# A change to a kernel

A Trainium2 kernel in Tile. Each change is traced through the code before it is run; then its result is given, and at the end why.

## The inputs

From the reference program:

~~~python
D_MODEL = 1024
BATCH = 1
SEQ = 1024
DEPTH = 1
N_META = 16
BLOCK = 128
HEAD_DIM = 64
ROPE_THETA = 10000.0
EPS = 1e-6
NEG_INF = -1e30
SA_HEADS = 8
SA_KV_HEADS = 1
TOPK_MAX = 256
IDX_HEADS = 4
IDX_DIM = 64
SW_HEADS = 8
SW_KV_HEADS = 2
WINDOW = 128
D_FF = 2816
IN_SIZES = (
    SA_HEADS * HEAD_DIM,
    SA_KV_HEADS * HEAD_DIM,
    SA_KV_HEADS * HEAD_DIM,
    IDX_HEADS * IDX_DIM,
    IDX_DIM,
    IDX_HEADS,
    SW_HEADS * HEAD_DIM,
    SW_KV_HEADS * HEAD_DIM,
    SW_KV_HEADS * HEAD_DIM,
    D_MODEL,
    D_MODEL,
)
IN_WIDTH = int(sum(IN_SIZES))
IN_SPLITS = tuple(int(v) for v in np.cumsum(IN_SIZES)[:-1])
kernel_name = "hybrid_dsa_swa_sink_macaron_meta"
_drawn_inputs = setup_inputs
def setup_inputs(seed: int = 0) -> dict:
    key = jax.random.key(seed)
    ks = jax.random.split(key, 20)
    f32 = jnp.float32
    nrm = lambda k, shape, fan_in: jax.random.normal(k, shape, f32) * (fan_in ** -0.5)
    gain = lambda k, shape: 1.0 + 0.01 * jax.random.normal(k, shape, f32)
    L = DEPTH
    return {
        "x": jax.random.normal(ks[0], (BATCH, SEQ, D_MODEL), f32),
        "meta_tokens": jax.random.normal(ks[1], (N_META, D_MODEL), f32),
        "norm_ffn1": gain(ks[2], (L, D_MODEL)),
        "w_ffn1_gate": nrm(ks[3], (L, D_MODEL, D_FF), D_MODEL),
        "w_ffn1_up": nrm(ks[4], (L, D_MODEL, D_FF), D_MODEL),
        "w_ffn1_down": nrm(ks[5], (L, D_FF, D_MODEL), D_FF),
        "norm_mix": gain(ks[6], (L, D_MODEL)),
        "w_in": nrm(ks[7], (L, D_MODEL, IN_WIDTH), D_MODEL),
        "sinks": 0.5 * jax.random.normal(ks[8], (L, SW_HEADS), f32),
        "w_branch_sparse": nrm(ks[9], (L, SA_HEADS * HEAD_DIM, D_MODEL), SA_HEADS * HEAD_DIM),
        "w_branch_swa": nrm(ks[10], (L, SW_HEADS * HEAD_DIM, D_MODEL), SW_HEADS * HEAD_DIM),
        "w_out": nrm(ks[11], (L, D_MODEL, D_MODEL), D_MODEL),
        "norm_ffn2": gain(ks[12], (L, D_MODEL)),
        "w_ffn2_gate": nrm(ks[13], (L, D_MODEL, D_FF), D_MODEL),
        "w_ffn2_up": nrm(ks[14], (L, D_MODEL, D_FF), D_MODEL),
        "w_ffn2_down": nrm(ks[15], (L, D_FF, D_MODEL), D_FF),
        "norm_final": gain(ks[16], (D_MODEL,)),
    }
def setup_inputs(seed=0):
    import zlib
    import numpy as np
    out = dict(_drawn_inputs(seed))
    spreads = {}
    factors = {'norm_ffn1': 8.0, 'norm_mix': 8.0, 'sinks': 8.0, 'norm_ffn2': 8.0, 'norm_final': 5.712}
    for name, (base, spread) in spreads.items():
        noise = np.random.default_rng([zlib.crc32(name.encode()), seed]).standard_normal(out[name].shape)
        drawn = base * np.exp(spread * noise) if base else spread * noise
        out[name] = __import__('jax').numpy.asarray(drawn.astype(out[name].dtype))
    for name, factor in factors.items():
        out[name] = (out[name] * factor).astype(out[name].dtype)
    return out
~~~

## The kernel

This version passes the check below. Parts that the changes do not touch are left out, as marked.

~~~python
from contextlib import ExitStack
import numpy as np
import concourse.bass as bass
import concourse.tile as tile
from concourse import mybir
from concourse._compat import with_exitstack
F16 = mybir.dt.float16
F32 = mybir.dt.float32
I32 = mybir.dt.int32
U16 = mybir.dt.uint16
AF = mybir.ActivationFunctionType
ALU = mybir.AluOpType
P = 128
D = 1024
KD = D // P
SEQ = 1024
META = 16
T = META + SEQ
DFF = 2816
NF = DFF // P
NB = SEQ // P
HD = 64
TOPK = 256
ORDERED = {mybir.EngineType.PE, mybir.EngineType.DVE, mybir.EngineType.Activation, mybir.EngineType.Pool}
NEG = -1e30
MARK = -3e38
EPS = 1e-6
WS = 256.0
HS = 0.25
HW = (528, 512)
HS0 = (0, 528, 1040)
SUB_ALL = (((0, 272), (272, 528)), ((0, 512),))
SUB_TOK = (((0, 512),), ((0, 512),))
F_GROUPS = ((0, 6), (6, 12), (12, 18), (18, 22))
def blocks_of(subs):
    out = []
    for c0, c1 in subs:
        if (c1 - c0) % P:
            out.append((c0, c0 + META))
            c0 += META
        while c0 < c1:
            out.append((c0, c0 + P))
            c0 += P
    return out
@with_exitstack
def layer_kernel(ctx: ExitStack, tc: tile.TileContext, xT, gains, wgu1, wd1, win, wvi, wbs, wbw, wout,
                 wgu2, wd2, sinks, rope, m_swa0, m_swa, m_sp0, eye, out):
    nc = tc.nc
    cst = ctx.enter_context(tc.tile_pool(name="cst", bufs=1))
    big = ctx.enter_context(tc.tile_pool(name="big", bufs=1))
    dram = ctx.enter_context(tc.tile_pool(name="dram", bufs=1, space=bass.MemoryType.DRAM))
    ph = {}
    def open_phase(name):
        ph["stack"] = ExitStack()
        ph["sb"] = ph["stack"].enter_context(tc.tile_pool(name="sb" + name, bufs=1))
        ph["ps"] = ph["stack"].enter_context(
            tc.tile_pool(name="ps" + name, bufs=1, space=bass.MemoryType.PSUM))
        ph["mix"] = name == "mix"
    def close_phase():
        ph["stack"].close()
    def hp(shape, dt, name):
        return big.tile(shape, dt, tag="hp", name=name, bufs=36)
    def ntmp(name):
        return big.tile([P, 528], F32, tag="nt", name=name, bufs=2)
    def tmp(shape, dt, name):
        return ph["sb"].tile(shape, dt, tag="t", name=name, bufs=6)
    def atmp(shape, dt, name):
        return ph["sb"].tile(shape, dt, tag="ta", name=name, bufs=2)
    def mcst(shape, dt, name, bufs=1):
        return ph["sb"].tile(shape, dt, tag=name, name=name, bufs=bufs)
    def mmps(name):
        return ph["ps"].tile([P, 512], F32, tag="mm", name=name, bufs=3)
    def qkps(name):
        return ph["ps"].tile([P, 512], F32, tag="qk", name=name, bufs=2)
    def trps(name):
        if not ph["mix"]:
            return ph["ps"].tile([P, ph["S"], 512], F32, tag="w", name=name, bufs=8 // ph["S"])[:, 0, :]
        return ph["ps"].tile([P, 512], F32, tag="tr", name=name, bufs=2)
    def small(w, name):
        pool = cst if name.startswith("n_") else ph["sb"]
        return pool.tile([P, w], F32, tag=name, name=name, bufs=2)
    def ptile(name):
        return ph["sb"].tile([P, T], F32, tag="P", name=name, bufs=3)
    open_phase("ffn1")
    ph["S"] = 2
    h = [[hp([P, HW[x]], F32, "h") for _ in range(KD)] for x in range(2)]
    def load_h(x):
        for k in range(KD):
            nc.sync.dma_start(h[x][k], xT[k][:, HS0[x]:HS0[x + 1]])
    load_h(0)
    ident = cst.tile([P, P], F32, name="ident")
    nc.sync.dma_start(ident, eye)
    g_all = cst.tile([P, 4, KD], F32, name="g_all")
    nc.sync.dma_start(g_all, gains)
    ones = cst.tile([P, 1], F32, name="ones")
    nc.vector.memset(ones, 1.0)
    def load_raw(src, n):
        st = big.tile([P, 1024], F32, tag="wst", name="wst", bufs=2)
        nc.sync.dma_start(st[:, :n], src)
        return st
    def split_w(sp, st, n):
        nc.scalar.activation(sp[:, 0, :n], st[:, :n], AF.Copy, scale=WS)
        nc.vector.scalar_tensor_tensor(sp[:, 1, :n], st[:, :n], WS, sp[:, 0, :n],
                                       op0=ALU.mult, op1=ALU.subtract)
    def wsp_tile():
        return big.tile([P, 2, 1024], F16, tag="wsp", name="wsp", bufs=4)
    def load_w(src, n, st=None):
        if st is None:
            st = load_raw(src, n)
        sp = wsp_tile()
        split_w(sp, st, n)
        return sp
    def mm3(ps, w, wcols, xt, xcols, start, stop):
        nc.tensor.matmul(ps, w[:, 0, wcols], xt[:, 0, xcols], start=start, stop=False)
        nc.tensor.matmul(ps, w[:, 0, wcols], xt[:, 1, xcols], start=False, stop=False)
        nc.tensor.matmul(ps, w[:, 1, wcols], xt[:, 0, xcols], start=False, stop=stop)
    def proj(ps, w, u, c0, c1):
        nk = len(u)
        for k in range(nk):
            mm3(ps, w, slice(k * P, (k + 1) * P), u[k], slice(c0, c1), k == 0, k == nk - 1)
    def square_into(k, hk, acc):
        w = hk.shape[1]
        if k == 0:
            nc.scalar.activation(acc[:, :w], hk, AF.Square)
        else:
            sq = ntmp("sq")
            nc.scalar.activation(sq[:, :w], hk, AF.Square)
            nc.vector.tensor_add(acc[:, :w], acc[:, :w], sq[:, :w])
    def new_acc():
        return big.tile([P, 528], F32, tag="acc", name="acc", bufs=2)
    def norm_stats(acc, subs):
        bl = blocks_of(subs)
        nb = len(bl)
        ps = trps("nsum")
        for j, (b0, _) in enumerate(bl):
            nc.tensor.matmul(ps[:, j:j + 1], acc[:, b0:b0 + P], ones, start=True, stop=True)
        a = small(8, "n_a")
        nc.vector.tensor_scalar(a[:, :nb], ps[:, :nb], 1.0 / D, EPS, op0=ALU.mult, op1=ALU.add)
        r = small(8, "n_r")
        nc.scalar.activation(r[:, :nb], a[:, :nb], AF.Sqrt)
        nc.vector.reciprocal(r[:, :nb], r[:, :nb])
        e = small(8, "n_e")
        nc.vector.tensor_mul(e[:, :nb], r[:, :nb], r[:, :nb])
        nc.vector.tensor_mul(e[:, :nb], e[:, :nb], a[:, :nb])
        nc.vector.tensor_scalar(e[:, :nb], e[:, :nb], -0.5, 1.5, op0=ALU.mult, op1=ALU.add)
        nc.vector.tensor_mul(r[:, :nb], r[:, :nb], e[:, :nb])
        return r
    def norm_bcast(r, subs):
        bl = blocks_of(subs)
        res = []
        for s0, s1 in subs:
            ps = trps("nbc")
            for j, (b0, b1) in enumerate(bl):
                if s0 <= b0 < s1:
                    nc.tensor.matmul(ps[:, b0 - s0:b1 - s0], r[:, j:j + 1].to_broadcast([P, P]),
                                     ident[:, :b1 - b0], start=True, stop=True)
            res.append((s0, s1, ps))
        return res
    def fpage(shape, dt, name):
        return ph["sb"].tile(shape, dt, tag="fp", name=name, bufs=27)
    def ftmp(name):
        return ph["sb"].tile([P, 528], F32, tag="ft", name=name, bufs=6)
    def fbtmp(name):
        return ph["sb"].tile([P, 528], F32, tag="fb", name=name, bufs=5)
    def wide(name):
        return ph["ps"].tile([P, ph["S"], 512], F32, tag="w", name=name, bufs=8 // ph["S"])
    def norm_u(r, hs, gi, subs, keep=False, saved=None):
        width = hs[0].shape[1]
        u = [hp([P, 2, width], F16, "u") for _ in range(KD)]
        rb = hp([P, width], F32, "rb") if keep else None
        for s0, s1, ps in norm_bcast(r, subs):
            w = s1 - s0
            for k in (range(KD) if saved is None else (0, 4, 1, 5, 2, 6, 3, 7)):
                if saved is not None and k % 4 < 2:
                    t = saved[k] = ftmp("un")
                else:
                    t = ntmp("un")
                nc.vector.scalar_tensor_tensor(t[:, :w], hs[k][:, s0:s1], g_all[:, gi, k:k + 1], ps[:, :w],
                                               op0=ALU.mult, op1=ALU.mult)
                nc.scalar.activation(u[k][:, 0, s0:s1], t[:, :w], AF.Copy)
                nc.vector.tensor_sub(u[k][:, 1, s0:s1], t[:, :w], u[k][:, 0, s0:s1])
            if keep:
                nc.scalar.activation(rb[:, s0:s1], ps[:, :w], AF.Copy)
        return (u, rb) if keep else u
    def ffn(u, rb, hs, gi, wgu, wd, other_half, passes, saved):
        S = ph["S"]
        wa = hs[0][0].shape[1] // S
        wb = 512 // S
        va = lambda t: t[:, :S * wa].rearrange("p (s w) -> p s w", s=S)
        vb = lambda t: t[:, :512].rearrange("p (s w) -> p s w", s=S)
        def split_x(dst, src):
            nc.scalar.activation(dst[:, 0, :], src, AF.Copy)
            nc.vector.tensor_sub(dst[:, 1, :], src, dst[:, 0, :])
        def new_hid(x):
            made[0] += 1
            shape = [P, 2, hs[x][0].shape[1]]
            if made[0] <= 11:
                return fpage(shape, F16, "hid")
            if made[0] <= 19:
                return hp(shape, F16, "hid")
            return big.tile(shape, F16, tag="nt", name="hid", bufs=2)
        made = [0]
        def halves_of(x):
            if x == 0:
                return [(s, s * wa, (s + 1) * wa) for s in range(S)]
            return [(0, 0, 512)]
        def plain(ps, w, tiles, x):
            for s, c0, c1 in halves_of(x):
                proj(ps[:, s, :c1 - c0], w, tiles, c0, c1)
        def pview(ps, x):
            return ps[:, :, :wa] if x == 0 else ps[:, 0:1, :512]
        def tview(t, x):
            return va(t) if x == 0 else t[:, None, :512]
        t_blocks = []
        def plain_pair(f):
            ws = [load_w(wgu[2 * f + i], 1024, raws.pop(0) if raws else None) for i in range(4)]
            vals = [None] * 4
            for x in range(2):
                if x == 1:
                    weights[0] = wide_weights(*jobs[0][1:3])
                    fetch(1)
                    t_blocks.extend(make_t())
                for i in range(2):
                    pg = wide("pg")
                    plain(pg, ws[2 * i], u[x], x)
                    s = fbtmp("silu")
                    nc.scalar.activation(tview(s, x), pview(pg, x), AF.Silu, scale=1.0 / WS)
                    if (x, i) == (0, 1):
                        other_half()
                    pu = wide("pu")
                    plain(pu, ws[2 * i + 1], u[x], x)
                    nc.vector.scalar_tensor_tensor(tview(s, x), pview(pu, x), HS / WS, tview(s, x),
                                                   op0=ALU.mult, op1=ALU.mult)
                    vals[2 * i + x] = s
            return vals
        def combine(a1, b1, a2, b2, t1):
            nc.gpsimd.tensor_sub(vb(t1), vb(b1), va(a1)[:, :, :wb])
            nc.gpsimd.tensor_sub(vb(b1), vb(b2), vb(b1))
            nc.gpsimd.tensor_sub(va(a1)[:, :, :wb], vb(b2), vb(t1))
            nc.gpsimd.tensor_sub(va(a2), va(a2), va(a1))
            return t1, a1, b1, a2
        WT = (512, S * wa, 512, S * wa)
        def make_t():
            res = [[], [], [], []]
            def gained(t, x, k):
                n = hs[x][k].shape[1]
                nc.vector.scalar_tensor_tensor(t[:, :n], hs[x][k], g_all[:, gi, k:k + 1], rb[x],
                                               op0=ALU.mult, op1=ALU.mult)
                return t
# ... lines 250 to 258 left out
                for lst, t, n in zip(res, combine(*tiles, ftmp("t1")), WT):
# ... lines 260 to 263 left out
        def product(ps, w, off, tiles, stride, n, start, stop):
            nk = len(tiles)
            for k in range(nk):
                wc = slice(off + k * P, off + (k + 1) * P)
                for j, (a, y) in enumerate(((0, 0), (0, 1), (1, 0))):
                    for s in range(S):
                        nc.tensor.matmul(ps[:, s, :n], w[:, a, wc], tiles[k][:, y, s * stride:s * stride + n],
                                         start=start and k == 0 and j == 0, stop=stop and k == nk - 1 and j == 2,
                                         skip_group_check=True)
        def sums(s1, s2, s3, s4, a11, a12, a21, a22):
            nc.vector.tensor_add(s1, a21, a22)
            nc.vector.tensor_sub(s2, s1, a11)
            nc.vector.tensor_sub(s3, a11, a21)
            nc.vector.tensor_sub(s4, a12, s2)
        def parts_of(x1, x2, x3, x4, n):
            return (x1, 0), (x1, n), (x2, 0), (x2, n), (x3, 0), (x3, n), (x4, 0)
        def high(sp, st, n):
            nc.scalar.activation(sp[:, 0, :n], st[:, :n], AF.Copy, scale=WS)
        def low(sp, st, n):
            nc.vector.scalar_tensor_tensor(sp[:, 1, :n], st[:, :n], WS, sp[:, 0, :n],
                                           op0=ALU.mult, op1=ALU.subtract)
        def sum_tiles():
            return [ph["sb"].tile([P, 1024], F32, tag="wS", name=n_, bufs=2) for n_ in ("sa", "sb")]
        def late_tiles():
            return (ph["sb"].tile([P, 2, 1024], F16, tag="ws", name="x3", bufs=2),
                    ph["sb"].tile([P, 2, 512], F16, tag="w4", name="x4", bufs=2))
# ... lines 290 to 303 left out
        weights, fetched = {}, {}
        def fetch(i):
            if i < len(jobs):
                n = 2 * jobs[i][3]
                fetched[i] = [load_raw(src, n) for src in jobs[i][1:3]]
# ... lines 309 to 336 left out
        def pump(t):
            while todo and t > 0:
                cost, step = todo.pop(0)
                step()
                t -= cost
        def drain():
            pump(1e9)
        def fast(weights, blocks, order):
            a11, a12, s2, s3, s1, s4, a22 = weights
            b11, b21, b22, t1, t2, t3, t4 = blocks
            what = {"p1": ("pa", a11, b11, wa, wa, True), "p6": ("pb", s2, t2, wa, wa, True),
                    "p7": ("pc", s3, t3, wb, wb, True), "p5": ("pd", s1, t1, wb, wb, True),
                    "c11": ("pa", a12, b21, wa, wa, False), "p74": ("pc", a22, t4, wa, wa, False),
                    "p53": ("pd", s4, b22, wb, wb, False)}
            banks = {}
            share = sum(c for c, _ in todo) / len(order)
            for name in order:
                bank, w, tiles, stride, n, start = what[name]
                if bank not in banks:
                    banks[bank] = wide(bank)
                ps = banks[bank]
                product(ps, *w, tiles, stride, n, start, True)
                pump(share)
                yield name, ps[:, :, :n]
            drain()
        UP = ("p1", "p6", "p7", "p5", "c11", "p74", "p53")
        DOWN = ("p1", "p7", "p5", "p6", "c11", "p74", "p53")
        turn = [0]
        def joint(blocks, order):
            i = turn[0]
            turn[0] += 1
            own = prepare(i + 1)
            todo.extend(own[:7] + tail[:4] + own[7:10] + tail[4:] + own[10:])
            tail.clear()
            return fast(weights.pop(i), blocks, order)
        def half_products(m, blocks, first, done):
            make = fbtmp if m else ftmp
            for what, ps in joint(blocks, UP):
# ... lines 375 to 381 left out
                elif what == "p7":
                    c22 = make("c22")
                    nc.vector.tensor_add(vb(c22), ps, va(base)[:, :, :wb])
                elif what == "p5":
                    nc.vector.tensor_add(vb(c22), ps, vb(c22))
                    done(3, c22, vb(c22))
                elif what == "p74":
                    c21 = make("c21")
                    nc.vector.tensor_add(va(c21), ps, va(base))
                    done(2, c21, va(c21))
                else:
                    c12 = va(base)[:, :, :wb]
                    nc.vector.tensor_add(c12, ps, c12)
                    done(1, base, c12)
        def gate_part(blocks):
            gates = [None] * 4
            def first(ps):
                t = ftmp("g11")
                nc.scalar.activation(va(t), ps, AF.Silu, scale=1.0 / WS)
                gates[0] = (t, va(t))
            def done(i, t, v):
                if i == 1:
                    c = ftmp("g12")
                    nc.scalar.activation(vb(c), v, AF.Silu, scale=1.0 / WS)
                    gates[1] = (c, vb(c))
                else:
                    nc.scalar.activation(v, v, AF.Silu, scale=1.0 / WS)
                    gates[i] = (t, v)
            half_products(0, blocks, first, done)
            return gates
        def up_part(blocks, gates):
            def done(i, v):
                g = gates[i][1]
                nc.vector.scalar_tensor_tensor(g, v, HS / WS, g, op0=ALU.mult, op1=ALU.mult)
            half_products(1, blocks, lambda ps: done(0, ps), lambda i, t, v: done(i, v))
            return [g[0] for g in gates]
        def add_down(d, x, ps, w, src=None):
            hv = va(hs[0][d])[:, :, :w] if x == 0 else vb(hs[1][d])
            nc.vector.scalar_tensor_tensor(hv, ps, DS, hv, op0=ALU.mult, op1=ALU.add)
        DS = 0.5 / (HS * WS)
        def fast_down(d, blocks):
            for what, ps in joint(blocks, DOWN):
                if what == "p1":
                    base = fbtmp("base")
                    nc.scalar.activation(va(base), ps, AF.Copy, scale=DS)
                elif what == "p6":
                    nc.vector.scalar_tensor_tensor(va(base), ps, DS, va(base), op0=ALU.mult, op1=ALU.add)
                    nc.gpsimd.tensor_add(vb(hs[1][d + 1]), vb(hs[1][d + 1]), va(base)[:, :, :wb])
                else:
                    e, x, w = {"c11": (d, 0, wa), "p7": (d + 1, 1, wb), "p5": (d + 1, 1, wb),
                               "p74": (d + 1, 0, wa), "p53": (d, 1, wb)}[what]
                    add_down(e, x, ps, w)
                    if what == "p74":
                        nc.gpsimd.tensor_add(va(hs[0][e]), va(hs[0][e]), va(base))
                    elif what == "p53":
                        nc.gpsimd.tensor_add(vb(hs[1][e]), vb(hs[1][e]), va(base)[:, :, :wb])
        jobs = []
        for f0, f1 in F_GROUPS:
# ... lines 440 to 445 left out
            if f1 < NF:
                for d in range(0, KD, 2):
                    o = 2 * f0 * P
                    jobs.append(("d", wd[d // 2][:, o:o + 2 * n], wd[d // 2][:, o + 2 * n:o + 4 * n], n))
        def split_later(lst, t, x, when=None):
            dst = new_hid(x)
            lst.append(dst)
            n = dst.shape[2]
            when = todo if when is None else when
            when.append((0, lambda: nc.scalar.activation(dst[:, 0, :], t[:, :n], AF.Copy)))
            when.append((0.7, lambda: nc.vector.tensor_sub(dst[:, 1, :], t[:, :n], dst[:, 0, :])))
        vals = plain_pair(0)
        blocks = (u[0][:4], u[0][4:], u[1][4:]) + tuple(t_blocks)
        with tc.manual_schedule(engines=ORDERED):
            for f0, f1 in F_GROUPS:
                last = f1 == NF
                made[0] = 0
                hid = []
                down = [[] for _ in range(7)]
                for f in range(f0, f1, 2):
                    if f:
                        vals = up_part(blocks, gates)
                    for i, c in enumerate((vals[0], vals[2], vals[3])):
                        split_later(down[i], c, i // 2)
                    if last:
# ... lines 471 to 475 left out
                    else:
                        spare = (ftmp if f == 0 else fbtmp)("t1")
                        quads = vals
                        todo.append((0, lambda: combine(*quads, spare)))
                        for i, t in ((0, spare), (2, vals[1]), (1, vals[0]), (3, vals[2])):
                            split_later(down[3 + i], t, i % 2 ^ 1, tail)
                    if f < NF - 2:
                        gates = gate_part(blocks)
                if not last:
                    for d in range(0, KD, 2):
                        fast_down(d, down)
        ready = None
        for x, subs, done in passes:
            c0, c1 = subs[0][0], subs[-1][1]
            full = c1 - c0 == hs[x][0].shape[1]
            acc = new_acc()
            for d in range(KD):
                nd = (f1 - f0) * P
                w = load_w(wd[d // 2][:, 2 * f0 * P + d % 2 * nd:2 * f0 * P + (d % 2 + 1) * nd], nd)
# ... lines 495 to 501 left out
                nc.vector.scalar_tensor_tensor(hv, pv, DS, hv, op0=ALU.mult, op1=ALU.add)
                square_into(d, hs[x][d][:, c0:c1], acc[:, c0:])
                if d == 0:
                    warm = small(1, "n_warm")
                    nc.scalar.activation(warm, acc[:, c0:c0 + 1], AF.Sqrt)
                if ready and d == 0:
                    r = norm_stats(*ready[:2])
                if ready and d == 1:
                    ready[2](r)
            ready = acc, subs, done
        return acc
    u1, rb1 = [], []
    def ffn1_norm(x):
        acc = new_acc() if x == 0 else acc_b
        for k in range(KD if x == 0 else 0):
            square_into(k, h[x][k], acc)
        u, rb = norm_u(norm_stats(acc, SUB_ALL[x]), h[x], 0, SUB_ALL[x], keep=True, saved=saved1 if x else None)
        u1.append(u)
        rb1.append(rb)
    saved1 = {}
    raws = [load_raw(wgu1[i], 1024) for i in range(2)]
    load_h(1)
    ffn1_norm(0)
    acc_b = new_acc()
    for k in range(KD):
        sq = acc_b if k == 0 else ftmp("sq")
        nc.gpsimd.tensor_mul(sq[:, :512], h[1][k], h[1][k])
        if k:
            nc.gpsimd.tensor_add(acc_b[:, :512], acc_b[:, :512], sq[:, :512])
    u2 = []
    hsp = dram.tile([KD, P, T], F32, name="hspill")
    def mix_norm(x, r):
        u2.append(norm_u(r, h[x], 1, SUB_ALL[x]))
        for k in range(KD):
            nc.sync.dma_start(hsp[k][:, HS0[x]:HS0[x + 1]], h[x][k])
    acc = ffn(u1, rb1, h, 0, wgu1, wd1, lambda: ffn1_norm(1),
              ((0, SUB_ALL[0], lambda r: mix_norm(0, r)), (1, SUB_ALL[1], None)), saved1)
    close_phase()
    open_phase("mix")
    cos, sin = [], []
    for lst, i in ((cos, 0), (sin, 1)):
        for x in range(2):
            t = hp([P, HW[x]], F32, "cs")
            nc.sync.dma_start(t, rope[i][:, HS0[x]:HS0[x + 1]])
            lst.append(t)
    msk0 = mcst([P, META + P], F32, "msk0")
    nc.sync.dma_start(msk0, m_swa0)
    msk1 = mcst([P, 2 * P], F32, "msk1")
    nc.sync.dma_start(msk1, m_swa)
# ... lines 551 to 559 left out
        for c0, c1 in subs:
# ... lines 561 to 574 left out
    def stack_q(ys, qt):
        scr = dram.tile([2, 2, P, 512], F16, tag="qscr", name="qscr", bufs=3)
        for half in range(2):
            nc.sync.dma_start(scr[:, half].rearrange("l r t -> r l t"), ys[half][:, :, :512])
        rows = scr.rearrange("l h (p j) t -> (l h p) j t", j=4)
        for i in range(2):
            nc.sync.dma_start(qt[i], rows[:, 2 * i:2 * i + 2, :])
    def stack_k(ys, kts, w):
        scr = dram.tile([2, P, 2, w], F16, tag=f"kscr{w}", name="kscr")
        for half in range(2):
            nc.sync.dma_start(scr[half], ys[half][:, :, :w])
        rows = scr.rearrange("h (p j) l t -> (h p) j l t", j=4)
        for j in range(4):
            for dup in range(2):
                nc.sync.dma_start(kts[j][64 * dup:64 * dup + 64, :, :w], rows[:, j])
    def q_half(w1, w2, x):
        qt = [hp([P, 2, 512], F16, "q") for _ in range(2)]
        c0 = META if x == 0 else 0
        stack_q(rope_split(w1, w2, x, ((c0, c0 + 512),)), qt)
        return qt
    kt = [[hp([P, 2, HW[x]], F16, "k") for _ in range(4)] for x in range(2)]
    qi, qs, qa = [], [], []
    VW = 196
# ... lines 598 to 600 left out
    def k_half(x):
        w1, w2 = load_w(win[0], 1024), load_w(win[1], 1024)
        stack_k(rope_split(w1, w2, x, SUB_ALL[x]), kt[x], HW[x])
    def q_groups(xs, first, n):
        res = [[] for _ in xs]
        for g in range(n):
            w1 = load_w(win[first + 2 * g], 1024)
            w2 = load_w(win[first + 2 * g + 1], 1024)
            for lst, x in zip(res, xs):
                lst.append(q_half(w1, w2, x))
        return res
# ... lines 612 to 632 left out
    def by_drop(b):
        return P * (b + 1) + META - TOPK < TOPK
    def v_meta(col_of):
        vm = mcst([P, 2, 512], F16, "vm")
        nc.gpsimd.memset(vm, 0.0)
        for hh in range(8):
            o = col_of(hh)
            nc.sync.dma_start(vm[16 * hh:16 * hh + 16, :, 64 * hh:64 * hh + 64], vt[0:16, :, 0, o:o + 64])
        return vm
    def pieces(w):
        n = -(-w // 512)
        step = -(-w // (n * 16)) * 16
        return [(c, min(w, c + step)) for c in range(0, w, step)]
    def qk(ps, qs, hh, b, head, c0, c1):
        lhs = qs[b // 4][hh // 4][(hh % 4) // 2][:, hh % 2, (b % 4) * P:(b % 4 + 1) * P]
        for x in range(2):
            s0, s1 = max(c0, HS0[x]), min(c1, HS0[x + 1])
            if s0 < s1:
                for hl in range(2):
                    nc.tensor.matmul(ps[:, s0 - c0:s1 - c0], lhs, kt[x][head][:, hl, s0 - HS0[x]:s1 - HS0[x]],
                                     start=hl == 0, stop=hl == 1)
    KA, KI, KS = 0, 1, 2
    sc = {}
    def score(b):
        w = META + P * (b + 1)
        raw = ph["sb"].tile([P, w], F32, tag=f"sc{b}", name=f"sc{b}")
        view = raw[:, ::-1] if by_drop(b) else raw
        wq = wn if by_drop(b) else wi
        for c0, c1 in pieces(w):
# ... lines 662 to 675 left out
    def by_max(b):
        w = META + P * (b + 1)
        raw, view = sc[b]
        drop = by_drop(b)
        for r in range((w - TOPK if drop else TOPK) // 8):
            m8 = small(8, f"m8_{b}")
            nc.vector.max(m8, raw)
            nc.vector.match_replace(out=raw, in_to_replace=m8, in_values=raw, imm_value=MARK)
        nc.vector.tensor_scalar(raw, raw, -2e38, NEG, op0=ALU.is_lt if drop else ALU.is_gt, op1=ALU.mult)
        if w - TOPK < P:
            nc.vector.tensor_add(view[:, w - P:], view[:, w - P:], sp0[:, META:])
    def search(bs):
        n = len(bs)
        nm = f"s{bs[0]}"
        def st(name, dt=I32, bufs=1):
            return mcst([P, n], dt, nm + name, bufs)
# ... lines 692 to 694 left out
        def accept(bias):
            s = st("S", F32, 2)
            for j, b in enumerate(bs):
                w = META + P * (b + 1)
                junk = ph["sb"].tile([P, T], F16, tag="jk", name="jk", bufs=1)
                nc.scalar.activation(junk[:, :w], sc[b][0], AF.Sign, bias=bias[:, j:j + 1],
                                     accum_out=s[:, j:j + 1])
            d = st("d", bufs=2)
            nc.vector.tensor_tensor(out=d, in0=s, in1=thr, op=ALU.is_ge)
            return d
# ... lines 705 to 720 left out
        for j, b in enumerate(bs):
            w = META + P * (b + 1)
            junk = ph["sb"].tile([P, T], F16, tag="jk", name="jk", bufs=1)
# ... lines 724 to 726 left out
        half = key.bitcast(U16).rearrange("p (n t) -> p n t", t=2)
        low, carry = st("low", F32), st("car", F32)
        nc.vector.tensor_tensor(out=low, in0=half[:, :, 0], in1=cnt, op=ALU.add)
        nc.vector.tensor_scalar(carry, low, 65536.0, None, op0=ALU.is_ge)
# ... lines 731 to 735 left out
    def select(b, kth):
        w = META + P * (b + 1)
        raw = sc[b][0]
        gt = ph["sb"].tile([P, T], F16, tag="jk", name="gt", bufs=1)[:, :w]
        eq = ph["sb"].tile([P, T], F16, tag="eq", name="eq", bufs=1)[:, :w]
# ... lines 741 to 749 left out
        nc.vector.tensor_scalar(raw, eq, -1.0, -NEG, op0=ALU.add, op1=ALU.mult)
    def transposed(srcs, pt, base):
        for i in range(0, len(srcs), 4):
            part = srcs[i:i + 4]
            n = len(part) * P
            ps = trps("ptr")
            for j, s in enumerate(part):
                nc.tensor.transpose(ps[:, j * P:(j + 1) * P], s, ident)
            o = (base + i) * P
            nc.scalar.activation(pt[:, 0, o:o + n], ps[:, :n], AF.Copy)
            nc.vector.tensor_sub(pt[:, 1, o:o + n], ps[:, :n], pt[:, 0, o:o + n])
    def mm_pv(ps, pt, po, v, start, stop=False):
        for n, (a, c) in enumerate(((0, 0), (1, 0), (0, 1))):
            nc.tensor.matmul(ps, pt[:, a, po:po + P], v[c], start=start and n == 0, stop=stop and n == 2,
                             skip_group_check=True)
    def finish(pv, rec, oT, b):
        o = atmp([P, 8, HD], F32, "o")
        nc.vector.tensor_mul(o, pv.rearrange("p (h d) -> p h d", h=8), rec[:, :, None].to_broadcast([P, 8, HD]))
        of = o.rearrange("p h d -> p (h d)")
        ps = trps("otr")
        for c in range(4):
            nc.tensor.transpose(ps[:, c * P:(c + 1) * P], of[:, c * P:(c + 1) * P], ident)
        q0 = (b % 4) * P
        psv = ps.rearrange("p (c q) -> p c q", c=4)
        nc.scalar.activation(oT[:, 0, :, q0:q0 + P], psv, AF.Copy)
        nc.vector.tensor_sub(oT[:, 1, :, q0:q0 + P], psv, oT[:, 0, :, q0:q0 + P])
    def pttile(name):
        return ph["sb"].tile([P, 2, 1024], F16, tag="PT", name=name, bufs=2)
    def swa_block(b, qs, oT):
        c0 = 0 if b == 0 else META + P * (b - 1)
        c1 = META + P * (b + 1)
# ... lines 781 to 806 left out
        pv = ph["ps"].tile([P, 512], F32, tag="pv", name="pv_s", bufs=1)
        first = True
# ... lines 809 to 828 left out
    def meta_pv(pv, pm, vm):
        pmt = mcst([P, 2, P], F16, "pmt")
        transposed([pm.rearrange("p h m -> p (h m)")], pmt, 0)
        mm_pv(pv, pmt, 0, (vm[:, 0, :], vm[:, 1, :]), False, stop=True)
    def sparse_block(b, qa, oT):
# ... lines 834 to 839 left out
        pv = ph["ps"].tile([P, 512], F32, tag="pv", name="pv_b", bufs=1)
# ... lines 841 to 864 left out
    def new_oT():
        return ph["sb"].tile([P, 2, 4, 512], F16, tag="oT", name="oT", bufs=3)
    def gated(x, gw, bw, oT):
        pg = mmps("p_gate")
        c0 = META if x == 0 else 0
        proj(pg, gw, u2[x], c0, c0 + 512)
        gt = tmp([P, 528], F32, "gt")
        nc.scalar.activation(gt[:, :512], pg, AF.Tanh, scale=0.5 / WS)
        pb = mmps("p_br")
        for c in range(4):
            for n, (a, y) in enumerate(((0, 0), (0, 1), (1, 0))):
                nc.tensor.matmul(pb, bw[:, a, c * P:(c + 1) * P], oT[:, y, c, :],
                                 start=c == 0 and n == 0, stop=c == 3 and n == 2)
        return gt, pb
# ... lines 879 to 897 left out
    def swa_merge(d):
        gw, bw = load_w(win[12 + d], 1024), load_w(wbw[d], 512)
        for x in range(2):
            mg = hp([P, 512], F32, "mg")
            gt, pb = gated(x, gw, bw, oT_w[x])
            nc.vector.scalar_tensor_tensor(mg, gt[:, :512], 1.0, pb, op0=ALU.add, op1=ALU.mult)
            merged[x].append(mg)
# ... lines 905 to 928 left out
    h2, u3, rb3, saved2 = [], [], [], {}
    def ffn2_norm(x, acc):
        u, rb = norm_u(norm_stats(acc, SUB_TOK[x]), h2[x], 2, SUB_TOK[x], keep=True, saved=saved2 if x else None)
        u3.append(u)
        rb3.append(rb)
# ... lines 934 to 948 left out
        acc = new_acc()
        c0 = META if x == 0 else HS0[1]
# ... lines 951 to 963 left out
    def write_out(x, c0, c1, r):
        (s0, s1, ps), = norm_bcast(r, ((c0, c1),))
        w = c1 - c0
        for k in range(KD):
            t = ftmp("yo")
            nc.vector.scalar_tensor_tensor(t[:, :w], h2[x][k][:, c0:c1], g_all[:, 3, k:k + 1], ps[:, :w],
                                           op0=ALU.mult, op1=ALU.mult)
            nc.sync.dma_start(out[k * P:(k + 1) * P, 512 * x + c0:512 * x + c1], t[:, :w])
    def last_pass(x, c0, c1):
        return x, ((c0, c1),), lambda r: write_out(x, c0, c1, r)
    passes = [last_pass(0, 0, 512), last_pass(1, 0, 512)]
    acc = ffn(u3, rb3, h2, 2, wgu2, wd2, lambda: ffn2_norm(1, acc), passes, saved2)
    x, subs, done = passes[-1]
    done(norm_stats(acc, subs))
    close_phase()
def _layout(inputs):
    a = {k: np.ascontiguousarray(v) for k, v in inputs.items()}
    def chunks(w):
        kin, n = w.shape
        return np.ascontiguousarray(w.reshape(kin // P, P, n // P, P).transpose(2, 1, 0, 3)).reshape(
            n // P, P, kin)
    xT = np.concatenate([a["meta_tokens"], a["x"][0]], axis=0).T
# ... lines 986 to 988 left out
    def gu(n):
        s = np.stack([chunks(a[f"w_ffn{n}_gate"][0]), chunks(a[f"w_ffn{n}_up"][0])], axis=1)
        return np.ascontiguousarray(s.reshape(2 * NF, P, D))
    def down(n):
        c = chunks(a[f"w_ffn{n}_down"][0])
        c = c.reshape(KD // 2, 2, P, NF, P)
        parts = []
        for f0, f1 in F_GROUPS[:-1]:
            ev, od = c[:, :, :, f0:f1:2], c[:, :, :, f0 + 1:f1:2]
            parts += [ev[:, 0], od[:, 0], ev[:, 1], od[:, 1]]
        parts += [c[:, 0, :, F_GROUPS[-1][0]:], c[:, 1, :, F_GROUPS[-1][0]:]]
        return np.ascontiguousarray(np.concatenate(parts, axis=2)).reshape(KD // 2, P, 2 * DFF)
# ... lines 1001 to 1004 left out
    qa, ka, va, qi, ki, wi, qs, ks, vs, ga, gb = [w[:, off[i]:off[i + 1]] for i in range(11)]
    def halves(heads):
        return [np.stack([x[:, 32 * i:32 * i + 32] for x in heads], axis=2).reshape(D, P) for i in range(2)]
    def heads(x, lo, hi):
        return [x[:, HD * i:HD * (i + 1)] for i in range(lo, hi)]
    cols = halves([ka, ki] + heads(ks, 0, 2)) + halves(heads(qi, 0, 4))
# ... lines 1011 to 1034 left out
_ORDER = ["xT", "gains", "wgu1", "wd1", "win", "wvi", "wbs", "wbw", "wout", "wgu2", "wd2", "sinks", "rope",
          "m_swa0", "m_swa", "m_sp0", "eye"]
def kernel(**inputs):
# ... lines 1038 to 1042 left out
    for name in _ORDER:
        arr = np.ascontiguousarray(r[name])
        arrays[f"in_{name}_dram"] = arr
        args.append(nc.dram_tensor(f"in_{name}_dram", arr.shape, mybir.dt.from_np(arr.dtype),
                                   kind="ExternalInput").ap())
    args.append(nc.dram_tensor("out_0_dram", (D, SEQ), F32, kind="ExternalOutput").ap())
# ... lines 1049 to 1054 left out
~~~

## The check

Each version is built for the chip and then run in the instruction-level simulator with its race detector on. The run must end, and the outputs must be finite and agree with the reference within bounds. A version can fail by a data race, a semaphore race, a deadlock, NaN or inf, wrong values, a read of memory that it has not written, or a refusal by the build. The simulator fills memory that was never written with NaN and refuses most reads of bytes that still belong to an earlier tile. Tile gives a tile its slot at its first write; tiles of one tag take their slots in the order in which the code first writes them, while other ready work may be reordered; a deadlock over slots is found when the kernel is built.

## Change 1, to the kernel above

~~~diff
--- before.py
+++ after.py
@@ -84,10 +84,9 @@
     open_phase("ffn1")
     ph["S"] = 2
     h = [[hp([P, HW[x]], F32, "h") for _ in range(KD)] for x in range(2)]
-    def load_h(x):
-        for k in range(KD):
-            nc.sync.dma_start(h[x][k], xT[k][:, HS0[x]:HS0[x + 1]])
-    load_h(0)
+    CUT = 272
+    for k in range(KD):
+        nc.sync.dma_start(h[0][k][:, :CUT], xT[k][:, :CUT])
     ident = cst.tile([P, P], F32, name="ident")
     nc.sync.dma_start(ident, eye)
     g_all = cst.tile([P, 4, KD], F32, name="g_all")
@@ -140,11 +139,12 @@
         nc.scalar.activation(r[:, :nb], a[:, :nb], AF.Sqrt)
         nc.vector.reciprocal(r[:, :nb], r[:, :nb])
         e = small(8, "n_e")
-        nc.vector.tensor_mul(e[:, :nb], r[:, :nb], r[:, :nb])
-        nc.vector.tensor_mul(e[:, :nb], e[:, :nb], a[:, :nb])
-        nc.vector.tensor_scalar(e[:, :nb], e[:, :nb], -0.5, 1.5, op0=ALU.mult, op1=ALU.add)
-        nc.vector.tensor_mul(r[:, :nb], r[:, :nb], e[:, :nb])
+        newton(r[:, :nb], e[:, :nb], a[:, :nb])
         return r
+    def newton(r, e, a):
+        nc.vector.scalar_tensor_tensor(e, r, -0.5, r, op0=ALU.mult, op1=ALU.mult)
+        nc.vector.tensor_mul(e, e, a)
+        nc.vector.scalar_tensor_tensor(r, e, 1.5, r, op0=ALU.add, op1=ALU.mult)
     def norm_bcast(r, subs):
         bl = blocks_of(subs)
         res = []
@@ -347,7 +347,7 @@
             what = {"p1": ("pa", a11, b11, wa, wa, True), "p6": ("pb", s2, t2, wa, wa, True),
                     "p7": ("pc", s3, t3, wb, wb, True), "p5": ("pd", s1, t1, wb, wb, True),
                     "c11": ("pa", a12, b21, wa, wa, False), "p74": ("pc", a22, t4, wa, wa, False),
-                    "p53": ("pd", s4, b22, wb, wb, False)}
+                    "p53": ("pd", s4, b22, wb, wb, False), "p3": ("pb", s4, b22, wb, wb, True)}
             banks = {}
             share = sum(c for c, _ in todo) / len(order)
             for name in order:
@@ -393,6 +393,32 @@
                     c12 = va(base)[:, :, :wb]
                     nc.vector.tensor_add(c12, ps, c12)
                     done(1, base, c12)
+        def first_products(m, blocks, first, done):
+            for what, ps in joint(blocks, FIRST):
+                if what == "p1":
+                    base = fbtmp("base")
+                    nc.scalar.activation(va(base), ps, AF.Copy)
+                elif what == "p3":
+                    c12 = ftmp("c12")
+                    nc.scalar.activation(vb(c12), ps, AF.Copy)
+                elif what == "c11":
+                    first(ps)
+                elif what == "p7":
+                    c22 = ftmp("c22")
+                    nc.vector.tensor_add(vb(c22), ps, va(base)[:, :, :wb])
+                elif what == "p5":
+                    nc.vector.tensor_add(vb(c22), ps, vb(c22))
+                    nc.vector.tensor_add(vb(c12), ps, vb(c12))
+                elif what == "p6":
+                    nc.vector.tensor_add(vb(c22), ps[:, :, :wb], vb(c22))
+                    done(3, c22, vb(c22))
+                    nc.vector.tensor_add(va(base), ps, va(base))
+                    nc.vector.tensor_add(vb(c12), va(base)[:, :, :wb], vb(c12))
+                    done(1, c12, vb(c12))
+                else:
+                    c21 = ftmp("c21")
+                    nc.vector.tensor_add(va(c21), ps, va(base))
+                    done(2, c21, va(c21))
         def gate_part(blocks):
             gates = [None] * 4
             def first(ps):
@@ -454,7 +480,223 @@
             when = todo if when is None else when
             when.append((0, lambda: nc.scalar.activation(dst[:, 0, :], t[:, :n], AF.Copy)))
             when.append((0.7, lambda: nc.vector.tensor_sub(dst[:, 1, :], t[:, :n], dst[:, 0, :])))
-        vals = plain_pair(0)
+        def first_pair():
+            sl = ((0, 0, 272), (0, 272, 528), (1, 0, 512))
+            W = [wide("pw") for _ in range(4)]
+            bank = lambda i, s: W[i][:, s % 2, :sl[s][2] - sl[s][1]]
+            acc = [new_acc(), new_acc()]
+            u = [[hp([P, 2, HW[x]], F16, "u") for _ in range(KD)] for x in range(2)]
+            un = [[None] * KD, [None] * KD]
+            vals = [None] * 4
+            sp = [wsp_tile() for _ in range(4)]
+            sqs = {}
+            nb = [3, 2, 4]
+            r_, a_ = {}, {}
+            def sq(s, k):
+                x, c0, c1 = sl[s]
+                if k == 0:
+                    t = acc[x][:, c0:c1]
+                else:
+                    t = sqs[s, k] = (ntmp if k % 2 else fbtmp)("sq")[:, :c1 - c0]
+                nc.scalar.activation(t, hs[x][k][:, c0:c1], AF.Square)
+            def add(s, k):
+                x, c0, c1 = sl[s]
+                nc.vector.tensor_add(acc[x][:, c0:c1], acc[x][:, c0:c1], sqs.pop((s, k)))
+            def whi(i):
+                nc.scalar.activation(sp[i][:, 0, :], raws[i], AF.Copy, scale=WS)
+            def wlo(i):
+                nc.vector.scalar_tensor_tensor(sp[i][:, 1, :], raws[i], WS, sp[i][:, 0, :],
+                                               op0=ALU.mult, op1=ALU.subtract)
+            def nblocks(s):
+                x, c0, c1 = sl[s]
+                return blocks_of(((c0, c1),))
+            def stats(s, ps):
+                x, c0, c1 = sl[s]
+                for j, (b0, _) in enumerate(nblocks(s)):
+                    nc.tensor.matmul(ps[:, j:j + 1], acc[x][:, b0:b0 + P], ones, start=True, stop=True)
+                a_[s] = small(8, "n_a")
+                r_[s] = small(8, "n_r")
+                nc.vector.tensor_scalar(a_[s][:, :nb[s]], ps[:, :nb[s]], 1.0 / D, EPS, op0=ALU.mult, op1=ALU.add)
+                nc.scalar.activation(r_[s][:, :nb[s]], a_[s][:, :nb[s]], AF.Sqrt)
+            def root(s):
+                n = nb[s]
+                nc.vector.reciprocal(r_[s][:, :n], r_[s][:, :n])
+                newton(r_[s][:, :n], small(8, "n_e")[:, :n], a_[s][:, :n])
+            def spread(s, ps, copy):
+                x, c0, c1 = sl[s]
+                for j, (b0, b1) in enumerate(nblocks(s)):
+                    nc.tensor.matmul(ps[:, b0 - c0:b1 - c0], r_[s][:, j:j + 1].to_broadcast([P, P]),
+                                     ident[:, :b1 - b0], start=True, stop=True)
+                ps = ps[:, :c1 - c0]
+                if copy:
+                    t = ftmp("rb")[:, :c1 - c0]
+                    nc.scalar.activation(t, ps, AF.Copy)
+                    return t
+                return ps
+            rb = {}
+            def un_(s, k):
+                x, c0, c1 = sl[s]
+                if un[x][k] is None:
+                    mk = (hp if k < 4 else fpage) if x == 0 else None
+                    un[x][k] = mk([P, 528], F32, "tu") if x == 0 else (
+                        fpage([P, 528], F32, "tu") if k < 4 else ftmp("tu"))
+                nc.vector.scalar_tensor_tensor(un[x][k][:, c0:c1], hs[x][k][:, c0:c1], g_all[:, gi, k:k + 1], rb[s],
+                                               op0=ALU.mult, op1=ALU.mult)
+            def uhi(s, k):
+                x, c0, c1 = sl[s]
+                nc.scalar.activation(u[x][k][:, 0, c0:c1], un[x][k][:, c0:c1], AF.Copy)
+            def ulo(s, k):
+                x, c0, c1 = sl[s]
+                nc.vector.tensor_sub(u[x][k][:, 1, c0:c1], un[x][k][:, c0:c1], u[x][k][:, 0, c0:c1])
+            count = {}
+            def mm(s, i, k):
+                x, c0, c1 = sl[s]
+                n = count[s, i] = count.get((s, i), 0) + 1
+                mm3(bank(i, s), sp[i], slice(k * P, (k + 1) * P), u[x][k], slice(c0, c1), n == 1, n == KD)
+            def silu(s, i):
+                x, c0, c1 = sl[s]
+                j = 2 * i + x
+                if vals[j] is None:
+                    vals[j] = fbtmp("silu")
+                nc.scalar.activation(vals[j][:, c0:c1], bank(2 * i, s), AF.Silu, scale=1.0 / WS)
+            def times(s, i):
+                x, c0, c1 = sl[s]
+                v = vals[2 * i + x][:, c0:c1]
+                nc.vector.scalar_tensor_tensor(v, bank(2 * i + 1, s), HS / WS, v, op0=ALU.mult, op1=ALU.mult)
+            for k in range(KD):
+                sq(0, k)
+                if k:
+                    add(0, k)
+            stats(0, W[0][:, 1, :])
+            whi(0)
+            root(0)
+            rb[0] = spread(0, W[1][:, 1, :], False)
+            un_(0, 0), uhi(0, 0), ulo(0, 0)
+            wlo(0), whi(1)
+            mm(0, 0, 0)
+            for k in (1, 2):
+                un_(0, k), uhi(0, k), ulo(0, k), mm(0, 0, k)
+            wlo(1), whi(2), sq(1, 0)
+            for k in (0, 1, 2):
+                mm(0, 1, k)
+            for k in (3, 4):
+                un_(0, k), uhi(0, k), ulo(0, k), sq(1, k - 2), mm(0, 0, k), mm(0, 1, k)
+            wlo(2), whi(3)
+            add(1, 1), add(1, 2)
+            for k in range(5):
+                mm(0, 2, k)
+            un_(0, 5), uhi(0, 5), ulo(0, 5), sq(1, 3), sq(1, 4)
+            for i in range(3):
+                mm(0, i, 5)
+            wlo(3)
+            for k in range(6):
+                mm(0, 3, k)
+            add(1, 3), add(1, 4)
+            un_(0, 6), uhi(0, 6), ulo(0, 6)
+            for k in (5, 6, 7):
+                sq(1, k), add(1, k)
+            for i in range(4):
+                mm(0, i, 6)
+            stats(1, W[0][:, 1, :])
+            un_(0, 7), uhi(0, 7), ulo(0, 7)
+            root(1)
+            for i in range(4):
+                mm(0, i, 7)
+            rb[1] = spread(1, W[3][:, 1, :], True)
+            for k in range(KD):
+                un_(1, k), uhi(1, k), ulo(1, k)
+                for i in range(4):
+                    mm(1, i, k)
+                if k == 1:
+                    silu(0, 0), silu(0, 1)
+                    times(0, 0), times(0, 1)
+                    sq(2, 0), sq(2, 1)
+                if k == 2:
+                    warm = small(1, "n_warm")
+                    nc.scalar.activation(warm, a_[1][:, 0:1], AF.Sqrt)
+                if k > 1 and k < 5:
+                    sq(2, 2 * k - 2), sq(2, 2 * k - 1) if k < 5 else None
+                    add(2, 2 * k - 3), add(2, 2 * k - 2)
+                if k == 5:
+                    add(2, 7)
+                    stats(2, W[0][:, 0, :])
+                if k == 6:
+                    root(2)
+                    rb[2] = spread(2, W[1][:, 0, :], True)
+            tb = [[None] * 4 for _ in range(4)]
+            order = (0, 4, 1, 5, 2, 6, 3, 7)
+            src = {}
+            for n, k in enumerate(order):
+                un_(2, k), uhi(2, k), ulo(2, k)
+                if n == 0:
+                    silu(1, 0), silu(1, 1)
+                if n == 2:
+                    times(1, 0), times(1, 1)
+                if n < 6:
+                    for i in range(4):
+                        mm(2, i, k)
+                if n % 2:
+                    i = k - 4
+                    t1 = ftmp("t1")
+                    combine(un[0][i], un[1][i], un[0][k], un[1][k], t1)
+                    for j, t in enumerate((t1, un[0][i], un[1][i], un[0][k])):
+                        src[j, i] = t
+            for i in range(4):
+                for k in order[6:]:
+                    mm(2, i, k)
+            r1, r2 = load_raw(jobs[0][1], 1024), load_raw(jobs[0][2], 1024)
+            x1 = ph["sb"].tile([P, 2, 1024], F16, tag="ws", name="x1", bufs=2)
+            x2 = wsp_tile()
+            sa, sb = sum_tiles()
+            x3, x4 = late_tiles()
+            lo, hi = slice(0, 512), slice(512, 1024)
+            weights[0] = parts_of(x1, x2, x3, x4, 512)
+            v = nc.vector
+            def split(j, i):
+                n = WT[j]
+                dst = tb[j][i] = fpage([P, 2, n], F16, "tb")
+                split_x(dst, src[j, i][:, :n])
+            high(x1, r1, 1024), low(x1, r1, 1024)
+            v.tensor_add(sb[:, lo], r2[:, lo], r2[:, hi])
+            v.tensor_sub(sa[:, lo], sb[:, lo], r1[:, lo])
+            split(0, 0), split(2, 0)
+            v.tensor_sub(sa[:, hi], r1[:, lo], r2[:, lo])
+            v.tensor_sub(sb[:, hi], r1[:, hi], sa[:, lo])
+            silu(2, 0), silu(2, 1)
+            high(x3, sb, 1024), low(x3, sb, 1024)
+            split(1, 0), split(3, 0)
+            split(0, 1), split(2, 1)
+            times(2, 0), times(2, 1)
+            high(x2, sa, 1024), low(x2, sa, 1024)
+            split(1, 1)
+            high(x4, r2[:, hi], 512), low(x4, r2[:, hi], 512)
+            for j in (0, 2, 1):
+                split(j, 2)
+            for j in (2, 0, 1):
+                split(j, 3)
+            for i in (1, 2, 3):
+                split(3, i)
+            fetch(1)
+            return vals, u, tb
+        def first_gate(blocks):
+            gates = [None] * 4
+            def first(ps):
+                t = ftmp("g11")
+                nc.scalar.activation(va(t), ps, AF.Silu, scale=1.0 / WS)
+                gates[0] = (t, va(t))
+            def done(i, t, v):
+                nc.scalar.activation(v, v, AF.Silu, scale=1.0 / WS)
+                gates[i] = (t, v)
+            first_products(0, blocks, first, done)
+            return gates
+        FIRST = ("p1", "p3", "c11", "p7", "p5", "p6", "p74")
+        if u is None:
+            with tc.manual_schedule(engines=ORDERED):
+                vals, u, t_blocks = first_pair()
+            parts = [first_gate]
+        else:
+            vals = plain_pair(0)
+            parts = [gate_part]
         blocks = (u[0][:4], u[0][4:], u[1][4:]) + tuple(t_blocks)
         with tc.manual_schedule(engines=ORDERED):
             for f0, f1 in F_GROUPS:
@@ -480,7 +722,7 @@
                         for i, t in ((0, spare), (2, vals[1]), (1, vals[0]), (3, vals[2])):
                             split_later(down[3 + i], t, i % 2 ^ 1, tail)
                     if f < NF - 2:
-                        gates = gate_part(blocks)
+                        gates = (parts.pop() if parts else gate_part)(blocks)
                 if not last:
                     for d in range(0, KD, 2):
                         fast_down(d, down)
@@ -510,32 +752,23 @@
                     ready[2](r)
             ready = acc, subs, done
         return acc
-    u1, rb1 = [], []
-    def ffn1_norm(x):
-        acc = new_acc() if x == 0 else acc_b
-        for k in range(KD if x == 0 else 0):
-            square_into(k, h[x][k], acc)
-        u, rb = norm_u(norm_stats(acc, SUB_ALL[x]), h[x], 0, SUB_ALL[x], keep=True, saved=saved1 if x else None)
-        u1.append(u)
-        rb1.append(rb)
-    saved1 = {}
     raws = [load_raw(wgu1[i], 1024) for i in range(2)]
-    load_h(1)
-    ffn1_norm(0)
-    acc_b = new_acc()
+    for i in (2, 3):
+        raws.append(ph["sb"].tile([P, 1024], F32, tag="wS", name="wst", bufs=2))
+    nc.sync.dma_start(raws[2], wgu1[2])
     for k in range(KD):
-        sq = acc_b if k == 0 else ftmp("sq")
-        nc.gpsimd.tensor_mul(sq[:, :512], h[1][k], h[1][k])
-        if k:
-            nc.gpsimd.tensor_add(acc_b[:, :512], acc_b[:, :512], sq[:, :512])
+        nc.sync.dma_start(h[0][k][:, CUT:], xT[k][:, CUT:HS0[1]])
+    nc.sync.dma_start(raws[3], wgu1[3])
+    for k in range(KD):
+        nc.sync.dma_start(h[1][k], xT[k][:, HS0[1]:])
     u2 = []
     hsp = dram.tile([KD, P, T], F32, name="hspill")
     def mix_norm(x, r):
         u2.append(norm_u(r, h[x], 1, SUB_ALL[x]))
         for k in range(KD):
             nc.sync.dma_start(hsp[k][:, HS0[x]:HS0[x + 1]], h[x][k])
-    acc = ffn(u1, rb1, h, 0, wgu1, wd1, lambda: ffn1_norm(1),
-              ((0, SUB_ALL[0], lambda r: mix_norm(0, r)), (1, SUB_ALL[1], None)), saved1)
+    acc = ffn(None, None, h, 0, wgu1, wd1, None,
+              ((0, SUB_ALL[0], lambda r: mix_norm(0, r)), (1, SUB_ALL[1], None)), None)
     close_phase()
     open_phase("mix")
     cos, sin = [], []
~~~

### Trace

1. The hunks, in order.
- Loads: `load_h` goes; `h[0][k][:, :272]` (tag `hp`) is loaded first.
- `newton`: the four VectorE instructions on `r`, `e`, `a` become three.
- `what` gains `p3`: bank `pb`, `s4`, `b22`, width `wb`, start True.
- `first_products`: order `FIRST`; `base` on tag `fb`; `c12`, `c22`, `c21` on `ft`.
- `first_pair`, `first_gate`: four PSUM tiles `W` (tag `w`), `sp` (`wsp`), `un` (`hp`, `fp`, `ft`), squares (`nt`, `fb`), `r1`, `r2` (`wst`), `sa`, `sb` (`wS`); reads `raws[i]`.
- `parts.pop()` picks the first gate function.
- Caller: `ffn1_norm` and the GpSimd squares go; `raws` grows to four tiles, two of `wst` and two of `wS`; the remaining `h` loads follow.

2. Loads and `newton`. `h[0]` gets columns 0:272 and 272:528, and `h[1]` gets 528:1040, so all bytes are written. `e = (r·-0.5)·r`, `e·a`, `r = (e+1.5)·r` equals the old `r·(1.5 − 0.5·r²·a)`. All operands are SBUF tiles starting at partition 0.

3. Does `stats` read unwritten columns of `acc`? For s=0, `blocks_of` gives starts 0, 16, 144, and `acc[x][:, b0:b0 + P]` reads up to column 272, exactly what `sq(0, 0)` wrote. For s=1 the starts are 272 and 400, ending at 528. For s=2 there are four starts, ending at 512. The counts 3, 2, 4 match `nb`. The adds cover k=1..7 for each slice; for s=2 they run (1,2), (3,4), (5,6), 7.

4. PSUM banks in `first_pair`. With S=2, `bufs = 8 // 2 = 4`, and the four `W` tiles fill all 8 banks. Slices 0 and 2 accumulate in half 0, slice 1 in half 1. Is an open group cleared or a live value overwritten?
- `stats(0)` and `stats(1)` write `W[0][:, 1]` while the group of `mm(0, 0, k)` is open in `W[0][:, 0]`. The Trainium skill, "PSUM — Partial Sum Buffer", states that a first matmul clears bits in the bank of its output only.
- `rb[0]` lives in `W[1][:, 1]`. Its last read, `un_(0, 7)`, precedes `mm(1, 1, 0)`.
- `rb[1]` in `W[3][:, 1]` is copied to `ft` before `mm(1, 3, 0)`.
- `stats(2)` at k=5 overwrites `W[0][:, 0]` after `silu(0, 0)` at k=1. `spread(2)` at k=6 overwrites `W[1][:, 0]` after `times(0, 0)`.
- `n == 1` starts and `n == KD` stops each of the 12 groups; each receives 8 calls (slice 2: six in the loop, two after).
No GpSimd instruction has a PSUM operand; `combine` works on `un` and `t1`.

5. Values of job 0. `sb[:, lo]` = a21+a22 = s1, `sa[:, lo]` = s2, `sa[:, hi]` = s3, `sb[:, hi]` = a12−s2 = s4. `x2` comes from `sa` and `x3` from `sb`, which matches `a11, a12, s2, s3, s1, s4, a22 = weights`. In `first_products`: c22 = p7+p1+p5+p6, c12 = p3+p5+(p1+p6), c21 = (p7+p74)+(p1+p6). `p6` restarts `pb` after `c12` has copied `p3` out. `p74` is 264 wide over 256 columns from `p7`; the start of `p7` cleared the bits of columns 256:264, so these are overwritten.

6. Slot counts in `first_pair`.
- `hp` (36): 16 `h`, 16 `u`, 4 `un[0][0..3]` = 36. Later 16 + 12 `u` + 8 `hid` = 36.
- `nt` (2): at k=3, squares (2,3) and (2,5) are live, with (2,1) added at k=2; peak 2.
- `ft` (6): at n=7, `rb[2]`, `un[1][7]` and four `t1` = 6 at most. Later `spare`, `c12`, `g11`, `c22`, `c21` = 5.
- `fp` (27): 8 `un` + 16 `tb` = 24 at most, then 16 + 11 `hid` = 27.
- `fb` (5): four `vals` and `base`.
- `wsp` (4): `x2` is first written by `high(x2, sa, 1024)`, after the last `mm(2, i, k)` on `sp`.
These tags all fit.

7. The removed call `plain_pair(0)` for the first FFN. It holds the only printed line that shrinks the list: `load_w(wgu[2 * f + i], 1024, raws.pop(0) if raws else None)`. Before the change the first FFN popped both entries. `first_pair` indexes instead, with `raws[i]` in `whi` and `wlo`, and pops nothing. The list still holds four tiles when the first `ffn` returns.

8. Who consumes them? The second call is `ffn(u3, rb3, h2, 2, wgu2, wd2, ...)`. There `u` is not None, so `vals = plain_pair(0)` runs. For i = 0..3 `raws` is non-empty, and `load_w` gets `st` set, skips `load_raw` and runs `split_w(sp, st, n)` on the old tile. `raws[0]` and `raws[1]` therefore get their last readers in the second FFN. Lines 905 to 928, 934 to 948 and 951 to 963 are left out; no printed line clears or rebinds `raws`.

9. What does that do to tag `wst`? `load_raw` allocates `big.tile([P, 1024], F32, tag="wst", name="wst", bufs=2)`, and `big` stays open for the whole kernel. Slot 0 holds `raws[0]` and slot 1 holds `raws[1]`. A slot is released only after the tile's last access, which step 8 puts in the second FFN. The third `wst` tile is `r1` in `r1, r2 = load_raw(jobs[0][1], 1024), load_raw(jobs[0][2], 1024)`. Its DMA waits for a free slot. `high(x1, r1, 1024)` waits for that DMA. ScalarE is in `ORDERED`, and that instruction comes before the rest of the first FFN. The mixer needs that FFN's result, and its own `load_w(win[0], 1024)` also needs `wst`. The `split_w` that would free the slot first writes a `wsp` tile, which takes its slot after the earlier `wsp` tiles, `x2` among them, and `x2` needs `sa` and so `r1`. The waits form a cycle on every schedule.

10. The `wS` tiles. `raws[2]` and `raws[3]` fill both slots of `wS` (`bufs=2`) and are likewise read in the second FFN, while `sa, sb = sum_tiles()` needs those slots inside `first_pair`. They also belong to pool `sbffn1`, which `close_phase()` closes before those reads. The Trainium skill does not say how the builder treats a read of a tile from a closed pool, so nothing is rested on it. Were the slots handed on regardless, the second FFN would read another tile's bytes in place of `wgu2[2]` and `wgu2[3]`.

11. Weighing. Steps 2 to 6 close: banks, values and slot peaks of the new schedule hold. The fault is the list `raws` left full. The slot cycle on `wst` is certain from the printed lines and is found when the kernel is built, before any simulation. A builder refusal over the closed pool is possible but not shown. A stale read or wrong weights would come only if the build got through. A pass needs a left-out line that resets `raws`. The forecast is a deadlock over slots at the load of `r1`.

Verdict before the run: it deadlocks (chance of passing: 17 in 100).

### Result

The version deadlocked.

~~~text
DeadlockException: Deadlock detected!
Tile wst_683 (needed by I-684, InstDMACopy from kernel.py::98) is waiting for a slot of tag 'wst' (without tag= or offset=, a tile's tag is its name) of pool 'big' (bufs=2); all of that tag's slots are held by wst_101, wst_99.
If the tiles on a line above must be live at the same time, raise bufs= for their tag or give some of them another tag.
  line 1282, in kernel: with tile.TileContext(nc) as tc:
~~~

## Trying a fix

Step 9 already found this. Its third `wst` tile, `r1`, is most likely `wst_683`, and its two unpopped list entries are the holders `wst_99` and `wst_101`; I-684 is the `load_raw` DMA. The repair empties `raws`, which also removes step 10's stale `wS` reads.

~~~diff
--- before.py
+++ after.py
@@ -678,4 +678,5 @@
                 split(3, i)
             fetch(1)
+            raws.clear()
             return vals, u, tb
         def first_gate(blocks):
~~~

After `first_pair` the list is empty, so the second `plain_pair` loads `wgu2` through `load_raw`. The last readers of both `wst` tiles are then `wlo(0)` and `wlo(1)`, ahead of `r1`; `wS` is freed likewise before `sb`. No tile or instruction is added. The recounted peaks, `hp` 36, `ft` 6, `fb` 5 and `fp` 27, are exact fits. A second fault in the new schedule or left-out lines remains the main risk. Chance of passing: 84 in 100.

The patched version passed the check.

The pass confirms that emptying `raws` suffices, with every other line of the change kept; the patched version was not run on a chip. It cures the fault for the check, adds no ordering and gives up nothing of the change. The forecast's "No tile or instruction is added" is false: the second `plain_pair` now makes four `load_raw` tiles, each with its DMA.

## Why change 1 failed

The rule that decides the case is Tile's: a tile keeps its slot until its last access in the whole kernel, and a later tile of the tag waits for a release while all of the tag's slots are held. Before the change, `raws.pop(0) if raws else None` in the first FFN's `plain_pair` protected these lines: it emptied the list, so the second FFN fell back on `load_raw`. More slots alone would leave `raws` full of the first FFN's weights (not run).

On a chip. The build stops while the instructions are being ordered, so no program exists and nothing reaches a chip.

The trace in hindsight. Steps 7 to 9 decided it, and they hold. Step 8 left open whether an unprinted line resets `raws`; the deadlock settles that. Step 10's conflict over `wS` is absent from the patched version, since `raws.clear()` drops all four entries; how the builder treats a read from a closed pool was not tested. Step 4 is wrong that the group of `mm(0, 0, k)` is open at `stats(0)`: that call comes before `mm(0, 0, 0)`. Only `stats(1)` falls within the open group, and it writes the other bank, so the step's conclusion stands. Step 6's peaks rest partly on the left-out `prepare` and omit tags `ws` and `w4`, so step 11 claimed more than step 6 shows. The failing build did not settle those peaks; the patched version builds and passes with the `bufs` of the change, so its slots suffice.

To carry over. When a change replaces a function that pops a shared list of preloaded tiles with one that indexes it, find the next consumer of that list. A late read keeps the tiles' slots held, so count the tag's `bufs` up to that read.
